# A change to a kernel

A Trainium2 kernel in raw Bass. Each change is traced through the code before it is run; then its result is given, and at the end why.

## The inputs

From the reference program:

~~~python
D_MODEL = 1024
BATCH = 1
SEQ = 256
DEPTH = 1
PLE_DIM = 256
EPS = 1e-6
GLA_HEADS = 4
GLA_DK = D_MODEL // 2 // GLA_HEADS
GLA_DV = D_MODEL // GLA_HEADS
GLA_RANK = 16
GLA_TAU = 16.0
GLA_CHUNK = 64
GLA_QK_W = GLA_HEADS * GLA_DK
GLA_V_W = GLA_HEADS * GLA_DV
ATT_GROUPS = ((128, 1), (512, 4), (2048, 16))
ATT_HEADS_PER_GROUP = 4
ATT_HEAD_DIM = 128
N_ATT_GROUPS = len(ATT_GROUPS)
N_ATT_HEADS = N_ATT_GROUPS * ATT_HEADS_PER_GROUP
ATT_W = ATT_HEADS_PER_GROUP * ATT_HEAD_DIM
ATT_BLOCK = 128
REL_BUCKETS = 32
REL_MAX_DIST = 2048
D_FF = 4 * D_MODEL
NEG_INF = -1e30
SPLIT_SIZES = (GLA_QK_W, GLA_QK_W, GLA_V_W, GLA_V_W, GLA_RANK,
               N_ATT_GROUPS * 3 * ATT_W, 2 * D_MODEL)
IN_COLS = sum(SPLIT_SIZES)
DEPTH_2 = 2
CHUNK = 64
N_MIXERS = 2
N_CONV_LAYERS = (DEPTH_2 + 1) // 2
N_MLA_LAYERS = DEPTH_2 // 2
D_FF_2 = 2816
FFN_RES_WEIGHT = 0.5
CONV_WIDTH = 31
N_HEADS = 8
QK_NOPE = 128
QK_ROPE = 64
V_HEAD = 128
Q_LORA = 512
KV_LORA = 256
Q_BLOCK = 128
def setup_inputs(seed=0):
    out = dict(first_inputs(seed))
    for name, value in second_inputs(seed + 1).items():
        if name != "x":
            out[name + "_2"] = value
    return out
def setup_inputs(seed=0):
    import zlib
    import numpy as np
    out = dict(_drawn_inputs(seed))
    spreads = {}
    factors = {'ln1': 3.483,
     'b_a': 3.555,
     'gla_gn': 7.559,
     'ln2': 3.054,
     'ln3': 54.508,
     'ffn_norm1_2': 5.117,
     'mix_norm_2': 4.343,
     'ffn_norm2_2': 5.973,
     'conv_norm_2': 4.15,
     'mla_q_norm_2': 8.0,
     'mla_kv_norm_2': 8.0,
     'final_norm_2': 8.084}
    for name, (base, spread) in spreads.items():
        noise = np.random.default_rng([zlib.crc32(name.encode()), seed]).standard_normal(out[name].shape)
        drawn = base * np.exp(spread * noise) if base else spread * noise
        out[name] = __import__('jax').numpy.asarray(drawn.astype(out[name].dtype))
    for name, factor in factors.items():
        out[name] = (out[name] * factor).astype(out[name].dtype)
    return out
~~~

## The kernel

This version passes the check below. Parts that the changes do not touch are left out, as marked.

~~~python
from contextlib import ExitStack
import numpy as np
import concourse.bass as bass
from concourse import mybir
F32 = mybir.dt.float32
F32R = mybir.dt.float32r
I32 = mybir.dt.int32
ACT = mybir.ActivationFunctionType
ALU = mybir.AluOpType
AX_X = mybir.AxisListType.X
P = 128
D = 1024
T = 256
NT = T // P
NC = D // P
# ... lines 16 to 22 left out
GLA_H, GLA_DK, GLA_DV, GLA_RANK, GLA_CHUNK = 4, 128, 256, 16, 64
GLA_QK, GLA_V = GLA_H * GLA_DK, GLA_H * GLA_DV
ATT_GROUPS = ((128, 1), (512, 4), (2048, 16))
ATT_G, ATT_H, HD = 3, 4, 128
ATT_W = ATT_H * HD
REL_BUCKETS, REL_MAX_DIST = 32, 2048
NEG = -1e30
FF1, FF2 = 4 * D, 2816
CONV_W = 31
MLA_H, NOPE, ROPE, VH, Q_LORA, KV_LORA = 8, 128, 64, 128, 512, 256
# ... lines 33 to 38 stand in the diff
GAINS = (("ln1", 8), ("ln2", 8), ("ln3", 8), ("gla_gn", 8), ("ln_f", 8), ("ffn_norm1_2", 16),
         ("mix_norm_2", 16), ("ffn_norm2_2", 16), ("conv_norm_2", 8), ("mla_q_norm_2", 4),
         ("mla_kv_norm_2", 2), ("final_norm_2", 8))
GAIN_AT, _n = {}, 0
for _name, _c in GAINS:
    GAIN_AT[_name] = _n
# ... lines 45 to 88 left out
def program(nc, a, out):
    with ExitStack() as ctx:
        def sb(name, shape, dt=F32):
            return ctx.enter_context(nc.sbuf_tensor(name, shape, dt))
        def sem(name):
            return ctx.enter_context(nc.semaphore(name))
        guard = nc.sbuf_tensor("plain", [P, 64, T], F32)
        plain = guard.__enter__()
        guard.__exit__(None, None, None)
        parts = sb("parts", [P, 32, 2, T], F32R)
# ... lines 99 to 106 left out
        t2, gated = work[:, 0:2, :], work[:, 2:4, :]
# ... lines 108 to 110 left out
        rstd = sb("rstd", [P, T])
        rstd2 = sb("rstd2", [P, T])
        root_tok = sb("root_tok", [P, NT])
        rstd_tok = sb("rstd_tok", [P, NT])
        ident = sb("ident", [P, P])
        ones = sb("ones", [P, P])
# ... lines 117 to 123 stand in the diff
        consts = sb("consts", [P, 2])
        blast = sb("blast", [P, 16])
        sbias = sb("sbias", [P, 2, ATT_G, T])
        logit = sb("logit", [P, 9 * P])
        probT = work[:, :, :].rearrange("p a b -> p (a b)")[:, 0:9 * P]
        wa2 = sbias[0:GLA_RANK + 1, 1, 0:2, :].rearrange("p a b -> p (a b)")
# ... lines 130 to 136 stand in the diff
        bias_dram = nc.dram_tensor("bias_rows", (ATT_G, ATT_H, BIAS_N), F32, kind="Internal").ap()
# ... lines 138 to 149 stand in the diff
            return plain[:, u:u + n, :].rearrange("p a b -> p (a b)")
        def bcast(ap, n):
            return ap.unsqueeze(1).to_broadcast([P, n, ap.shape[-1]])
        relout = flat(56, 5)[0:ATT_H, 0:ATT_G * BIAS_N]
        def rows(ap):
            return ap.rearrange("(k p) n -> p k n", p=P)
        def cols(ap, at=0, width=W):
# ... lines 157 to 184 left out
        for g in (2, 0, 1):
            at, u = COL_ATT + g * 3 * ATT_W, 24 + 12 * g
# ... lines 187 to 204 left out
        pw1 = a["conv_w_pw1_2"][0]
# ... lines 206 to 222 left out
        by = {p.name: p for p in phases}
# ... lines 224 to 243 left out
        after = {"w_out": "mlp1", "mlp2": "w_pg", "pw2": "ffn2_up0", "ffn1_down0": "pw1", "ffn2_down0": "ffn1_up1",
                 "ffn1_down1": "mla_a", "w_o": "ffn2_up1"}
        norms, pairs, sums = {}, {}, 0
        for name, n in (("w_in", 4), ("mlp1", 4), ("w_pg", 4), ("ln_f", 4), ("ffn1_up0", 4), ("pw1", 4), ("conv", 4),
# ... lines 248 to 250 left out
            pairs[name] = (sums, n)
            sums += n
        pair_of = {"w_out": "mlp1", "mlp2": "w_pg", "w_pp": "ln_f", "ffn1_down0": "pw1", "pw2": "ffn2_up0",
                   "ffn2_down0": "ffn1_up1", "ffn1_down1": "mla_a", "w_o": "ffn2_up1", "ffn2_down1": "final"}
        norm_at = {"gla_q": "w_in", "mlp1": "mlp1", "w_pg": "w_pg", "ffn1_up0": "ffn1_up0", "pw1": "pw1",
# ... lines 256 to 262 stand in the diff
                    probT[:, at + n:at + 3 * n], stat[:, 8 * par:8 * par + 6])
        def logit_banks(ng, par):
            if ng == 1:
                return misc[:, par, 0:P], misc[:, par, P:3 * P]
            return misc[:, 0, 0:ng * P], misc_flat[:, 512:512 + 2 * ng * P]
# ... lines 268 to 271 left out
        s_rows = sem("s_rows")
        s_setup = sem("s_setup")
        s_x = sem("s_x")
        s_p = sem("s_p")
# ... lines 276 to 281 stand in the diff
        used = sem("used")
        lohalf_done = sem("lohalf_done")
        val_done = sem("val_done")
        ready = sem("ready")
        gate_in = sem("gate_in")
        gate_out = sem("gate_out")
        new_x = sem("new_x")
        squared = sem("squared")
        summed = sem("summed")
        norm_sum = sem("norm_sum")
        norm_root = sem("norm_root")
        norm_read = sem("norm_read")
        kept = sem("kept")
        const_ready = sem("const_ready")
        dve = sem("dve")
        actq = sem("actq")
        pool = sem("pool")
        s_pe = sem("s_pe")
        s_dv = sem("s_dv")
        s_ac = sem("s_ac")
        order = {"pe": {}, "dv": {}, "ac": {}}
        def name_steps(engine, names):
            for n in names:
                order[engine][n] = len(order[engine]) + 1
        def one_ahead(first, others):
            names = [f"mla0.{first}"]
            for h in range(MLA_H):
# ... lines 309 to 331 stand in the diff
            e.wait_ge(s_dv, order["dv"][n])
        def ac_did(e, n):
            e.wait_ge(s_ac, order["ac"][n])
        def locate(s):
# ... lines 336 to 338 left out
        def _(sp):
            at = 0
            for name, n in GAINS:
                v = a[name]
# ... lines 343 to 349 stand in the diff
            sp.dma_start(posi, a["positions_2"][0].partition_broadcast(P)).then_inc(s_setup, 16)
            sp.dma_start(onehot, a["bias_c"].rearrange("b g j -> b (g j)")).then_inc(s_setup, 16)
            sp.dma_start(relrow[0:REL_BUCKETS, :], a["rel_bias"]).then_inc(s_setup, 16)
            sp.dma_start(wa2[0:GLA_RANK, :], a["w_a2"][0]).then_inc(s_setup, 16)
            sp.dma_start(wa2[GLA_RANK:GLA_RANK + 1, :], a["b_a"]).then_inc(s_setup, 16)
            def load(p, g, j, s0, i, per):
                if s0 >= RAW:
                    sp.wait_ge(lo_done, lin(s0 - RAW + 1, RING, i))
                kn = p.kns[j]
                if p.evac[0] in ("swiglu", "glu"):
                    where = (lin(g // 2, per // 2, i), g % 2)
                else:
                    where = lin(g, per, i)
# ... lines 363 to 368 stand in the diff
                        for g in groups:
                            for j in range(len(p.kns)):
                                load(p, g, j, p.block(g, j), None, 0)
                    else:
                        with sp.Fori(0, turns) as i:
# ... lines 374 to 377 left out
            sp.dma_start(out[0].rearrange("(t p) n -> p t n", p=P),
                         flat(0, 8).rearrange("p (t n) -> p t n", t=NT)).then_inc(s_out, 16)
            sp.wait_ge(s_out, 16)
# ... lines 381 to 385 left out
        def _(pe):
            mm = nc.tensor.matmul
            def product_group(p, g, i, per, first):
# ... lines 389 to 392 left out
                for j, kn in enumerate(p.kns):
# ... lines 394 to 415 left out
                    last.then_inc(used, 1)
            def norm_sum_step(name, width=2, token=False):
# ... lines 418 to 421 left out
                for c in range(2):
                    last = mm(misc[:, 3, 0:T], ones[:, :], acc[:, c, :], start=(c == 0), stop=(c == 1),
                              skip_group_check=True)
                if token:
                    for t in range(NT):
                        for c in range(2):
                            last = mm(misc[:, 3, T + t:T + t + 1], acc[:, c, t * P:(t + 1) * P], ones[:, 0:1],
                                      start=False, stop=(c == 1), skip_group_check=True)
                last.then_inc(norm_sum, 1)
# ... lines 431 to 441 stand in the diff
                          relrow[:, g * ATT_H:(g + 1) * ATT_H], onehot[:, g * BIAS_N:(g + 1) * BIAS_N],
                          start=True, stop=True)
            last.then_inc(s_pe, 1)
            pe.wait_ge(s_x, 16)
            xrow = flat(0, 8).rearrange("p (t n) -> p t n", t=NT)
            for q in range(4):
# ... lines 448 to 454 left out
                last.then_inc(s_pe, 1)
            def gla_step(k):
                if k == 0:
# ... lines 458 to 461 left out
                    last.then_inc(s_pe, 1)
                if k == 1:
# ... lines 464 to 469 left out
                    last.then_inc(s_pe, 1)
                if k == 2:
# ... lines 472 to 477 left out
                    last.then_inc(s_pe, 1)
# ... lines 479 to 482 left out
                    last.then_inc(s_pe, 1)
                if k == 3:
                    ac_did(pe, "ktok")
                    dv_did(pe, "attn")
                    for n in range(3):
# ... lines 488 to 490 left out
                        for h in range(GLA_H):
                            at = (n % 2) * 1024 + h * GLA_DV
# ... lines 493 to 496 left out
                        last.then_inc(s_pe, 1)
                if k == 4:
# ... lines 499 to 512 left out
                    last.then_inc(s_pe, 1)
                if k == 5:
# ... lines 515 to 519 left out
                    last.then_inc(s_pe, 1)
            def attend(name, step, ng, qk, value, bias, masked=0, par=0):
                l0, l1, p0, p1, _ = softmax_places(ng, par)
                if step == "qk":
                    o0, o1 = logit_banks(ng, par)
                    for g in range(ng):
                        for t, o in ((0, o0[:, g * P:(g + 1) * P]), (1, o1[:, g * T:(g + 1) * T])):
                            terms = qk(g)
                            for n, (q, k) in enumerate(terms):
                                mm(o, q[:, t * P:(t + 1) * P], k[:, 0:(t + 1) * P], start=(n == 0), stop=False,
                                   skip_group_check=True)
                            m = masked * t
                            last = mm(o[:, m:], flip[:, :], bias[:, g, (1 - t) * P + m:T], start=False, stop=True,
                                      skip_group_check=True)
                    last.then_inc(s_pe, 1)
                if step == "pT":
# ... lines 536 to 540 left out
                    last.then_inc(s_pe, 1)
                if step == "pv":
                    ac_did(pe, f"{name}.pT")
                    o = misc[:, 3, 0:T] if ng > 1 else ps[:, 0, par, 0:T]
                    for g in range(ng):
                        mm(o[:, 0:P], value(g, 0), p0[:, g * P:(g + 1) * P], start=(g == 0), stop=False,
                           skip_group_check=True)
# ... lines 548 to 552 left out
                    last.then_inc(s_pe, 1)
            def att_head(h, step):
                if step == "qk":
                    pe.wait_ge(s_bias[h % 2], 16 * (h // 2 + 1))
                    if h == 0:
                        pe.wait_ge(kept, by["att_v1"].kept0 + 2)
                        dv_did(pe, "og")
                if step == "pv" and h:
                    dv_did(pe, f"att{h - 1}.o")
# ... lines 562 to 567 stand in the diff
                if step == "pv" and h >= 2:
                    dv_did(pe, f"mla{h - 2}.o")
                r = (h % 2) * ROPE
                attend(f"mla{h}", step, 1,
                       lambda g: [(plain[:, 20 + h, :], plain[:, 32 + h, :]),
# ... lines 573 to 575 left out
            for p in phases:
                for groups, turns in p.segments():
# ... lines 578 to 582 left out
                    for g in groups:
# ... lines 584 to 592 left out
                        if p.name == "w_pg" and g == 2:
                            pe.wait_ge(s_p, 16)
                            for k in range(2):
                                for t in range(NT):
# ... lines 597 to 602 stand in the diff
                    gla_step(5)
# ... lines 604 to 616 stand in the diff
                    norm_sum_step("ckv", token=True)
                if p.name == "ukv_v":
                    pe.wait_ge(kept, by["ukv_v"].kept0 + 4)
                    for n in range(2):
# ... lines 621 to 623 left out
                        last.then_inc(s_pe, 1)
                    mm(misc[:, 2, 0:T], ropec[:, 1:1 + P], plain[:, 6, :], start=True, stop=True).then_inc(s_pe, 1)
# ... lines 626 to 638 left out
            last.then_inc(s_pe, 1)
        @block.scalar
        def _(act):
            act_fn = nc.scalar.activation
            mine = [0]
            def step(ins):
                mine[0] += 1
                ins.then_inc(actq, 1)
                act.wait_ge(actq, mine[0])
            sides = [0]
            def settle():
                sides[0] += 1
                act.wait_ge(s_ac, sides[0])
            def round_block(p, g, j, s0, i):
                slot, kn = s0 % RING, p.kns[j]
                act.wait_ge(raw_landed[s0 % RAW], lin(landed[s0], 16 * RING // RAW, i))
                if s0 >= RING:
                    act.wait_ge(used, lin(s0 - RING + 1, RING, i))
# ... lines 657 to 666 left out
            def take_lohalf(p, g, i, per):
                G = p.group0 + g
                nch = p.width // P
                act.wait_ge(used, lin(p.block(g, len(p.kns) - 1) + 1, RING if i is not None else 0, i))
                if G >= 2:
                    act.wait_ge(val_done, lin(G - 1, per, i))
                nc.scalar.copy(lohalf[:, G % 2, 0:nch, :], ps[:, G % 2, 0:nch, T:2 * T]).then_inc(lohalf_done, 1)
            def square_pair(name, c, src):
                q = pairs[name][0] + c
                act.wait_ge(new_x, q + 1)
                if q >= 2:
                    act.wait_ge(summed, q - 1)
                act_fn(sq[:, q % 2, :, :], src, ACT.Square).then_inc(squared, 1)
            def norm_step(name, features=D, token=False):
# ... lines 681 to 685 left out
                if token:
                    last = act_fn(root_tok[:, :], misc[:, 3, T:T + NT], ACT.Sqrt, bias=consts[:, 0:1],
                                  scale=1.0 / features)
                last.then_inc(norm_root, 1)
            def evacuate(p, g, i, per):
                kind = p.evac[0]
                take_lohalf(p, g, i, per)
                if kind == "func":
                    n = p.gate0 + g
                    act.wait_ge(gate_in, n + 1)
                    act_fn(units(p.evac[2] + 2 * g, 2), t1[:, :, :], p.evac[1]).then_inc(gate_out, 1)
# ... lines 697 to 705 left out
            def gla_step(k):
                if k == 0:
                    dv_did(act, "abs")
                    step(act_fn(flat(28, 4), flat(28, 4), ACT.Exp, scale=-1.0))
                    nc.scalar.activation(flat(28, 4), flat(28, 4), ACT.Ln, bias=1.0).then_inc(s_ac, 1)
                    settle()
                if k == 1:
                    dv_did(act, "b")
                    act_fn(flat(40, 4), flat(36, 4), ACT.Exp)
                    act_fn(flat(44, 4), flat(36, 4), ACT.Exp, scale=-1.0).then_inc(s_ac, 1)
# ... lines 716 to 718 left out
                    act_fn(flat(48, 4), flat(48, 4), ACT.Exp).then_inc(s_ac, 1)
                    settle()
                if k == 2:
                    pe_did(act, "koutT")
                    dv_did(act, "gla_in")
                    nc.scalar.copy(flat(40, 4), misc_flat[:, 1024:2048]).then_inc(s_ac, 1)
                    settle()
                if k == 4:
                    pe_did(act, "o")
                    nc.scalar.copy(flat(24, 8), misc_flat[:, :]).then_inc(s_ac, 1)
                    settle()
                if k == 5:
                    pe_did(act, "osum")
                    act_fn(flat(44, 4), misc_flat[:, 0:1024], ACT.Sqrt, bias=consts[:, 0:1], scale=1.0 / GLA_DV
                           ).then_inc(s_ac, 1)
                    settle()
            def attend(name, ng, what, par=0):
                l0, l1, p0, p1, st = softmax_places(ng, par)
                if what == "exp":
# ... lines 738 to 740 left out
                    act_fn(l1, o1, ACT.Exp, bias=st[:, 3:4], accum_out=st[:, 5:6]).then_inc(s_ac, 1)
                    settle()
                if what == "pT":
# ... lines 744 to 746 left out
                    nc.scalar.copy(p1, o1).then_inc(s_ac, 1)
# ... lines 748 to 755 left out
            act_fn(cos[:, :], rstd[:, :], ACT.Sin, scale=-0.5, bias=consts[:, 1:2]).then_inc(s_ac, 1)
            settle()
            for p in phases:
                for groups, turns in p.segments():
# ... lines 760 to 766 left out
                    for g in groups:
# ... lines 768 to 771 left out
                        if p.name == "gates" and g % 2 == 1:
                            attend(f"att{g // 2}", ATT_G, "exp")
                        if (p.name == "gates" and g % 2 == 0 and g) or (p.name == "y_gla" and g == 0):
                            attend(f"att{g // 2 - 1 if g else 3}", ATT_G, "pT")
# ... lines 776 to 787 stand in the diff
                    gla_step(5)
                if p.name == "w_pp":
                    norm_step("ln_f")
# ... lines 791 to 802 stand in the diff
                if p.name == "ukv_v":
                    attend("mla0", 1, "exp", 0)
                    for h in range(MLA_H):
                        if h + 1 < MLA_H:
# ... lines 807 to 810 left out
        def _(v):
            vec = nc.vector
            TT, TS, STT = vec.tensor_tensor, vec.tensor_scalar, vec.scalar_tensor_tensor
            mine = [0]
            loop = [None, 0]
            def step(ins):
                mine[0] += 1
                ins.then_inc(dve, 1)
                v.wait_ge(dve, lin(mine[0], loop[1], loop[0]))
            def done(name, ins):
                ins.then_inc(s_dv, 1)
                v.wait_ge(s_dv, order["dv"][name])
            def keep(p, g, ins):
                ins.then_inc(kept, 1)
                v.wait_ge(kept, p.kept0 + g + 1)
            def rest_block(p, g, j, s0, i):
                slot, kn = s0 % RING, p.kns[j]
                v.wait_ge(hi_done, lin(s0 + 1, RING, i))
# ... lines 829 to 838 left out
            def split_gained(dst, src, at, n):
                for c in range(n):
                    ins = TS(dst[:, c, 0, :], src[:, c, :], gain[:, at + c:at + c + 1], None, ALU.mult)
# ... lines 842 to 845 left out
            def split(dst, src, n):
                step(vec.tensor_copy(dst[:, :, 0, :], src))
                TT(dst[:, :, 1, :], src, dst[:, :, 0, :].bitcast(F32), ALU.subtract).then_inc(ready, n)
            def norm_step(name, dst=rstd, token=False):
# ... lines 850 to 852 left out
                vec.reciprocal(dst[:, :], root[:, :]).then_inc(norm_read, 1)
# ... lines 854 to 860 left out
            def evacuate(p, g, i, per):
# ... lines 862 to 866 left out
                if kind == "keep":
                    r = rstd2 if p.name in ("ukv_nope",) else rstd
                    scale = p.evac[2] if len(p.evac) > 2 else 1.0
                    keep(p, g, STT(units(p.evac[1] + 2 * g, nch), val[:, 0:nch, :], scale, bcast(r[:, :], nch),
                                   ALU.mult, ALU.mult))
                if kind == "keep_sq":
                    name, c = ("cq" if g < 2 else "ckv"), g % 2
                    TT(units(2 * g, 2), val[:, :, :], r2, ALU.mult).then_inc(new_x, 1)
                    v.wait_ge(new_x, pairs[name][0] + c + 1)
                if kind == "keep_tok":
                    for t in range(NT):
                        ins = TS(plain[:, p.evac[1] + 2 * g + t, :], val[:, t, :], rstd_tok[:, t:t + 1], None, ALU.mult)
                    keep(p, g, ins)
                if kind == "func":
# ... lines 881 to 883 left out
                    TT(t1[:, :, :], val[:, :, :], r2, ALU.mult).then_inc(gate_in, 1)
                    v.wait_ge(gate_in, n + 1)
                if kind in ("swiglu", "glu") and g % 2 == 0:
                    n = p.gate0 + g // 2
                    v.wait_ge(gate_out, lin(n, per // 2, i))
                    TT(t1[:, :, :], val[:, :, :], r2, ALU.mult).then_inc(gate_in, 1)
                    v.wait_ge(gate_in, lin(n + 1, per // 2, i))
                if kind in ("swiglu", "glu") and g % 2 == 1:
                    n, c = p.gate0 + g // 2, lin(g - 1, per, i)
                    if kind == "glu":
# ... lines 894 to 900 stand in the diff
                if kind == "relu2":
                    c = lin(2 * g, 2 * per, i)
                    step(STT(t2[:, :, :], val[:, :, :], 0.0, val[:, :, :], ALU.max, ALU.mult))
                    split(parts[:, bass.ds(c, 2), :, :], t2[:, :, :], 2)
                if kind == "times":
                    v.wait_ge(gate_out, by["gates"].gate0 + 8)
# ... lines 907 to 914 left out
                if kind == "resid":
# ... lines 916 to 920 left out
                    STT(xs, val[:, :, :], p.evac[1], xs, ALU.mult, ALU.add).then_inc(new_x, 1)
                    v.wait_ge(new_x, pairs[pair_of[p.name]][0] + g + 1)
                    if p.evac[2] is not None:
                        split_gained(xa[:, 2 * g:2 * g + 2, :, :], xs, p.evac[2] + 2 * g, 2)
                if kind == "ple":
                    v.wait_ge(gate_out, by["w_pg"].gate0 + 4)
                    xs = x[:, 2 * g:2 * g + 2, :]
# ... lines 928 to 933 stand in the diff
                    pe_did(v, "z")
                    done("z", vec.tensor_copy(flat(24, 4), misc_flat[:, 0:1024]))
                    done("abs", STT(flat(28, 4), flat(24, 4), -1.0, flat(24, 4), ALU.mult, ALU.max))
                    ac_did(v, "log")
# ... lines 938 to 956 left out
                if k == 3:
# ... lines 958 to 960 left out
                    for n in (1, 2):
                        pe_did(v, f"upd{n}")
                        for h in range(GLA_H):
                            at = (n % 2) * 1024 + h * GLA_DV
                            ins = STT(plain[:, 52 + n * 4 + h, :], plain[:, 48 + n * 4 + h, :],
# ... lines 966 to 971 left out
                if k == 5:
                    v.wait_ge(gate_out, by["hr"].gate0 + 4)
# ... lines 974 to 978 left out
                    for c in range(NC):
                        at = GAIN_AT["gla_gn"] + c
                        ins = STT(units(16 + c)[:, 0, :], units(24 + c)[:, 0, :], gain[:, at:at + 1],
                                  units(16 + c)[:, 0, :], ALU.mult, ALU.mult)
                    done("og", ins)
            def attend(name, ng, what, dst=None, par=0):
# ... lines 985 to 991 left out
                if what == "norm":
# ... lines 993 to 995 left out
                    done(f"{name}.norm", TS(l1, l1, st[:, 1:2], None, ALU.mult))
                if what == "o":
                    pe_did(v, f"{name}.pv")
                    done(f"{name}.o", vec.tensor_copy(dst, misc[:, 3, 0:T] if ng > 1 else ps[:, 0, par, 0:T]))
# ... lines 1000 to 1008 stand in the diff
            done("rel", vec.tensor_copy(relout[:, 2 * BIAS_N:3 * BIAS_N], misc[0:ATT_H, 3, 0:BIAS_N]))
            for c in range(4):
                pe_did(v, f"xT{c}")
                vec.tensor_copy(x[:, 2 * c:2 * c + 2, :], misc[:, c, :].rearrange("p (k t) -> p k t", k=2)
                                ).then_inc(new_x, 1)
                v.wait_ge(new_x, c + 1)
# ... lines 1015 to 1033 left out
            step(TS(cos[:, :], ang, -2.0, 1.0, ALU.mult, ALU.add))
            done("setup", vec.tensor_copy(sin[:, :], turn))
            for p in phases:
                if p.name == "y_gla":
                    split(parts[:, 12:16, :, :], units(16, 4), 4)
# ... lines 1039 to 1045 stand in the diff
                        per_turn = {"relu2": 2 * 4, "swiglu": 2 * 2}[p.evac[0]]
                        with v.Fori(0, turns) as i:
                            loop[:] = [i, per_turn]
                            for g in groups:
# ... lines 1050 to 1056 left out
                    for g in groups:
                        for j in range(len(p.kns)):
                            ahead(p, g, j, None)
                        if g == 0 and p.name in norm_at:
                            norm_step(norm_at[p.name], token=p.name == "ha")
                        if p.name == "w_pg" and g == 2:
                            pe_did(v, "pT")
# ... lines 1064 to 1073 stand in the diff
                            h = g // 2 - 1 if g else 3
                            attend(f"att{h}", ATT_G, "o", plain[:, 60 + h, :])
                            if h == 3:
                                split(parts[:, 24:28, :, :], units(60, 4), 4)
# ... lines 1078 to 1081 left out
                if p.name == "w_pp":
                    norm_step("ln_f")
                    for c in range(4):
                        xs = x[:, 2 * c:2 * c + 2, :]
                        step(TT(t2[:, :, :], xs, bcast(rstd[:, :], 2), ALU.mult))
                        at = GAIN_AT["ln_f"] + 2 * c
                        TS(x[:, 2 * c, :], t2[:, 0, :], gain[:, at:at + 1], None, ALU.mult)
                        TS(x[:, 2 * c + 1, :], t2[:, 1, :], gain[:, at + 1:at + 2], None, ALU.mult
                           ).then_inc(new_x, 1)
                        v.wait_ge(new_x, pairs["ffn1_up0"][0] + c + 1)
# ... lines 1092 to 1127 stand in the diff
                    done("cqn", vec.tensor_copy(stat[:, 6:7], consts[:, 0:1]))
                    norm_step("ckv", rstd2, token=True)
                    split_gained(parts[:, 8:10, :, :], units(4, 2), GAIN_AT["mla_kv_norm_2"], 2)
                    done("ckvn", vec.tensor_copy(stat[:, 6:7], consts[:, 0:1]))
                if p.name == "ukv_v":
                    for n in range(2):
# ... lines 1134 to 1138 left out
                        ins = TT(q, q, t1[:, :, :], ALU.add)
# ... lines 1140 to 1158 left out
            for c in range(NC):
                at = GAIN_AT["final_norm_2"] + c
                ins = STT(plain[:, 8 + c, :], x[:, c, :], gain[:, at:at + 1], rstd[:, :], ALU.mult, ALU.mult)
# ... lines 1162 to 1165 left out
        def _(pl):
            gp = nc.gpsimd
            mine = [0]
            def step(ins):
                mine[0] += 1
                ins.then_inc(pool, 1)
                pl.wait_ge(pool, mine[0])
            step(gp.memset(ident[:, :], 0.0))
            step(gp.affine_select(out=ident[:, :], in_=ident[:, :], compare_op=ALU.not_equal, fill=1.0, base=0,
                                  pattern=[[-1, P]], channel_multiplier=1))
            step(gp.memset(flip[:, :], 0.0))
            step(gp.affine_select(out=flip[:, :], in_=flip[:, :], compare_op=ALU.not_equal, fill=1.0,
                                  base=1 - P, pattern=[[1, P]], channel_multiplier=1))
            step(gp.memset(relrow[REL_BUCKETS:REL_BUCKETS + 1, :], 1.0))
            step(gp.memset(consts[:, 0:1], EPS))
            step(gp.memset(consts[:, 1:2], TWO_PI / 4))
            step(gp.memset(ha, 1.0))
            step(gp.memset(tri[:, :], 1.0 / 16.0))
# ... lines 1184 to 1190 stand in the diff
                    pl.dma_start(bias_dram.rearrange("g h j -> h g j"), relout.rearrange("h (g j) -> h g j", g=ATT_G)
                                 ).then_inc(s_rel, 16)
                    pl.wait_ge(s_rel, 16)
                    pe_did(pl, "z")
                    for h in range(ATT_H):
                        if h >= 2:
                            dv_did(pl, f"att{h - 2}.max")
# ... lines 1198 to 1203 stand in the diff
                                 ).then_inc(s_p, 16)
                if norms[name] >= 1:
                    pl.wait_ge(norm_sum, norms[name])
                for c in range(n):
                    q = q0 + c
                    pl.wait_ge(squared, q + 1)
                    if c == 0:
                        gp.tensor_copy(acc[:, :, :], sq[:, q % 2, :, :]).then_inc(summed, 1)
                    else:
                        pl.wait_ge(summed, q)
                        gp.tensor_tensor(acc[:, :, :], acc[:, :, :], sq[:, q % 2, :, :], ALU.add).then_inc(summed, 1)
# ... lines 1215 to 1242 left out
~~~

## The check

Each version is built for the chip and then run in the instruction-level simulator with its race detector on. The run must end, and the outputs must be finite and agree with the reference within bounds. A version can fail by a data race, a semaphore race, a deadlock, NaN or inf, wrong values, a read of memory that it has not written, or a refusal by the build. The simulator fills memory that was never written with NaN and refuses most reads of bytes that still belong to an earlier tile.

## Change 1, to the kernel above

~~~diff
--- before.py
+++ after.py
@@ -33,6 +33,9 @@
 MLA_CHUNK = 64
 ROPE_THETA = 10000.0
 BIAS_N = 384
+UPAD = T + CONV_W + 1
+SHIFTED = T + 4 * 7
+SHIFTS = 16 * 16
 COL_HA = 2 * GLA_QK + 2 * GLA_V
 COL_ATT = COL_HA + GLA_RANK
 COL_GATE = COL_ATT + ATT_G * 3 * ATT_W
@@ -117,7 +120,8 @@
         tri = sb("tri", [P, P])
         flip = sb("flip", [P, P])
         gain = sb("gain", [P, GAIN_N])
-        taps = sb("taps", [P, NC, CONV_W])
+        taps = sb("taps", [P, 2 * P])
+        quad = sb("quad", [P, 32])
         ropec = sb("ropec", [P, 1 + P])
         cos = sb("cos", [P, T])
         sin = sb("sin", [P, T])
@@ -130,7 +134,7 @@
         ha = sbias[0:32, 1, 2, :]
         stat = sb("stat", [P, 16])
         gain_rows = logit[0:GAIN_N, 0:P]
-        dw_rows = logit[0:CONV_W, P:P + D]
+        dw_rows = sbias[:, 0, 0, :]
         relrow = t1[0:REL_BUCKETS + 1, 0, 0:ATT_G * ATT_H]
         onehot = probT[0:REL_BUCKETS + 1, :]
         posi = t1[:, 1, :].bitcast(I32)
@@ -138,12 +142,6 @@
         ps = ctx.enter_context(nc.psum_tensor("ps", [P, 2, 2, 512], F32))
         misc = ctx.enter_context(nc.psum_tensor("misc", [P, 4, 512], F32))
         misc_flat = misc[:, :, :].rearrange("p a b -> p (a b)")
-        def diag(c, j):
-            n = (c - 5) * CONV_W + j
-            if n < 9:
-                return logit[:, n * P:(n + 1) * P]
-            n -= 9
-            return plain[:, 18 + n // 2, (n % 2) * P:(n % 2 + 1) * P]
         def units(u, n=1):
             return plain[:, u:u + n, :]
         def flat(u, n=1):
@@ -256,7 +254,11 @@
                    "ffn2_up0": "ffn2_up0", "ffn1_up1": "ffn1_up1", "mla_a": "mla_a", "ffn2_up1": "ffn2_up1",
                    "ha": "w_in"}
         del norm_at["gla_q"]
-        upad = flat(0, 9)[:, 0:NC * (T + CONV_W - 1)].rearrange("p (c t) -> p c t", c=NC)
+        upad = flat(8, 5)[:, 0:4 * UPAD].rearrange("p (s c t) -> p s c t", s=2, c=2)
+        def shifted(i):
+            return flat(13 + 9 * (i % 2), 9)[:, 0:8 * SHIFTED].rearrange("p (c q t) -> p c q t", c=2, q=4)
+        def conv_w(c):
+            return flat(44 + 4 * c if c < 5 else 31 + 4 * (c - 5), 4).rearrange("p (m q n) -> p m q n", m=8, q=4)
         def softmax_places(ng, par):
             n, at = ng * P, par * 3 * P
             return (logit[:, at:at + n], logit[:, at + n:at + 3 * n], probT[:, at:at + n],
@@ -276,6 +278,9 @@
         s_rel = sem("s_rel")
         s_bias = [sem(f"s_bias{b}") for b in range(2)]
         s_out = sem("s_out")
+        s_dw = sem("s_dw")
+        s_shift = [sem(f"s_shift{b}") for b in range(2)]
+        conv_w_ready = sem("conv_w_ready")
         raw_landed = [sem(f"raw_landed{i}") for i in range(RAW)]
         hi_done = sem("hi_done")
         lo_done = sem("lo_done")
@@ -309,23 +314,24 @@
                 names += [f"mla{h + 1}.{first}"] if h + 1 < MLA_H else []
                 names += [f"mla{h}.{s}" for s in others]
             return names
-        name_steps("pe", ["gainT", "tapsT", "rel"] + [f"xT{c}" for c in range(4)]
+        name_steps("pe", ["gainT", "rel"] + [f"xT{c}" for c in range(4)]
                    + ["z", "cum", "scores", "koutT", "upd0", "upd1", "upd2", "o", "osum", "att0.qk"]
                    + [n for h in range(3) for n in (f"att{h}.pT", f"att{h}.pv", f"att{h + 1}.qk")]
-                   + ["att3.pT", "att3.pv", "pT", "conv5", "conv6", "conv7", "rope_q0", "rope_q1", "rope_k"]
+                   + ["att3.pT", "att3.pv", "pT", "tapsT", "conv0", "conv1", "conv2", "conv3", "rope_q0", "rope_q1", "rope_k"]
                    + one_ahead("qk", ("pT", "pv")) + ["outT"])
         mla_dv = ["mla0.max"]
         for h in range(MLA_H):
             mla_dv += [f"mla{h + 1}.max"] if h + 1 < MLA_H else []
             mla_dv += [f"mla{h}.norm"] + ([f"mla{h - 1}.o"] if h else [])
-        name_steps("dv", ["gain", "taps", "rel", "trig", "setup", "z", "abs", "log", "b", "blast", "gla_in", "attn"]
+        name_steps("dv", ["gain", "rel", "trig", "setup", "z", "abs", "log", "b", "blast", "gla_in", "attn"]
                    + ["st0", "st1", "st2", "osq", "og"]
                    + [f"att{h}.{s}" for h in range(ATT_H) for s in ("max", "norm", "o")]
-                   + ["ple_free", "lnf", "glu", "conv", "convn", "cqn", "ckvn", "rope_q", "rope_k"]
+                   + ["ple_free", "taps", "lnf", "glu0", "glu1", "glu2", "glu3"] + [f"convn{i}" for i in range(4)]
+                   + ["cqn", "ckvn", "rope_q", "rope_k"]
                    + mla_dv + ["mla7.o", "final", "out"])
         name_steps("ac", ["trig", "log", "expb", "expd", "ktok", "o", "oroot"]
                    + [f"att{h}.{s}" for h in range(ATT_H) for s in ("exp", "pT")]
-                   + ["diag5", "diag6", "diag7", "conv"] + one_ahead("exp", ("pT",)))
+                   + ["conv0", "conv1", "conv2", "conv3"] + one_ahead("exp", ("pT",)))
         def pe_did(e, n):
             e.wait_ge(s_pe, order["pe"][n])
         def dv_did(e, n):
@@ -343,7 +349,6 @@
                 v = v if len(v.shape) == 1 else v.rearrange("a n -> (a n)")
                 sp.dma_start(gain_rows[at:at + n, :], v.rearrange("(c p) -> c p", p=P)).then_inc(s_rows, 16)
                 at += n
-            sp.dma_start(dw_rows, a["conv_w_dw_2"][0]).then_inc(s_rows, 16)
             sp.dma_start(flat(0, 8).rearrange("p (t n) -> p t n", t=NT),
                          a["x"][0].rearrange("(t p) n -> p t n", p=P)).then_inc(s_x, 16)
             sp.dma_start(ropec[:, :], a["rope_c"]).then_inc(s_setup, 16)
@@ -363,6 +368,15 @@
                 pieces = p.src(where, p.k0[j], kn)
                 for c, n, src in pieces:
                     sp.dma_start(raw[:, s0 % RAW, 0:kn, c:c + n], src).then_inc(raw_landed[s0 % RAW], 16)
+                if p.name in ("pw1", "pw2") and (s0 - by["pw1"].block0) % 4 == 2 and s0 >= by["pw1"].block0 + 10:
+                    n = (s0 - by["pw1"].block0 - 10) // 4
+                    dv_did(sp, f"glu{n}")
+                    if n >= 2:
+                        pe_did(sp, f"conv{n - 2}")
+                    for h in range(4):
+                        for q in range(4):
+                            sp.dma_start(shifted(n)[32 * h:32 * h + 32, :, q, :],
+                                         upad[32 * q:32 * q + 32, n % 2, :, h:h + SHIFTED]).then_inc(s_shift[n % 2], 16)
             for p in phases:
                 for groups, turns in p.segments():
                     if turns is None:
@@ -431,11 +445,8 @@
             def transpose_to(dst, src, n=P):
                 return nc.tensor.transpose(dst, src, ident[0:n, 0:n])
             pe.wait_ge(const_ready, 1)
-            pe.wait_ge(s_rows, 16 * (len(GAINS) + 1))
+            pe.wait_ge(s_rows, 16 * len(GAINS))
             transpose_to(ps[:, 0, 0, 0:GAIN_N], gain_rows, GAIN_N).then_inc(s_pe, 1)
-            for c in range(NC):
-                last = transpose_to(ps[:, 0, 1, c * 32:c * 32 + CONV_W], dw_rows[:, c * P:(c + 1) * P], CONV_W)
-            last.then_inc(s_pe, 1)
             pe.wait_ge(s_setup, 16 * 6)
             for g in range(ATT_G):
                 last = mm(ps[0:ATT_H, 1, g % 2, 0:BIAS_N] if g < 2 else misc[0:ATT_H, 3, 0:BIAS_N],
@@ -562,6 +573,16 @@
                 attend(f"att{h}", step, ATT_G, lambda g: [(plain[:, 24 + 12 * g + h, :], plain[:, 28 + 12 * g + h, :])],
                        lambda g, t: plain[:, 32 + 12 * g + 2 * (h // 2) + t, (h % 2) * P:(h % 2) * P + P],
                        sbias[:, h % 2, :, :])
+            def conv_pair(i):
+                pe.wait_ge(s_shift[i % 2], SHIFTS * (i // 2 + 1))
+                pe.wait_ge(conv_w_ready, 5 if i < 2 else NC)
+                for c in range(2):
+                    for m in range(8):
+                        for q in range(4):
+                            last = mm(misc[32 * q:32 * q + 32, i, c * T:(c + 1) * T], conv_w(2 * i + c)[:, m, q, :],
+                                      shifted(i)[:, c, q, 4 * m:4 * m + T], start=(m == 0), stop=(m == 7),
+                                      skip_group_check=True)
+                last.then_inc(s_pe, 1)
             def mla_head(h, step):
                 if step == "qk" and h == 0:
                     dv_did(pe, "rope_k")
@@ -597,6 +618,13 @@
                                     last = transpose_to(misc[:, 0, k * T + t * P:k * T + (t + 1) * P],
                                                         plain[:, 40 + t, k * P:(k + 1) * P])
                             last.then_inc(s_pe, 1)
+                        if p.name == "w_pg" and g == 3:
+                            pe.wait_ge(s_dw, 16 * 16)
+                            for h in range(2):
+                                last = transpose_to(misc[:, 1, h * P:(h + 1) * P], dw_rows[:, h * P:(h + 1) * P])
+                            last.then_inc(s_pe, 1)
+                        if p.name == "pw1" and g in (3, 5, 7):
+                            conv_pair(g // 2 - 1)
                 if p.name == "hr":
                     gla_step(4)
                 if p.name == "att_q2":
@@ -604,13 +632,7 @@
                 if p.name == "w_pp":
                     norm_sum_step("ln_f")
                 if p.name == "pw1":
-                    dv_did(pe, "glu")
-                    for c in range(5, NC):
-                        ac_did(pe, f"diag{c}")
-                        for j in range(CONV_W):
-                            last = mm(misc[:, c - 5, 0:T], diag(c, j), upad[:, c, j:j + T],
-                                      start=(j == 0), stop=(j == CONV_W - 1), skip_group_check=True)
-                        last.then_inc(s_pe, 1)
+                    conv_pair(3)
                     norm_sum_step("conv")
                 if p.name == "mla_kr":
                     norm_sum_step("cq")
@@ -776,12 +798,8 @@
                         evacuate(p, g, None, 0)
                         if p.name == "hr":
                             gla_step(g)
-                        if p.name == "pw1" and g in (1, 3, 5):
-                            c = 5 + g // 2
-                            for j in range(CONV_W):
-                                last = act_fn(diag(c, j), ident[:, :], ACT.Copy, scale=taps[:, c, j:j + 1])
-                            last.then_inc(s_ac, 1)
-                            settle()
+                        if p.name == "pw1" and g in (4, 6):
+                            square_pair("conv", g // 2 - 2, units(g - 4, 2))
                 if p.name == "hr":
                     gla_step(4)
                 if p.name == "att_q2":
@@ -791,12 +809,13 @@
                     for c in range(4):
                         square_pair("ffn1_up0", c, x[:, 2 * c:2 * c + 2, :])
                 if p.name == "pw1":
-                    for c in range(4):
-                        square_pair("conv", c, units(10 + 2 * c, 2))
+                    for c in (2, 3):
+                        square_pair("conv", c, units(2 * c, 2))
                     norm_step("conv")
-                    dv_did(act, "convn")
-                    act_fn(units(10, 8), units(10, 8), ACT.Silu).then_inc(s_ac, 1)
-                    settle()
+                    for i in range(4):
+                        dv_did(act, f"convn{i}")
+                        act_fn(units(2 * i, 2), units(2 * i, 2), ACT.Silu).then_inc(s_ac, 1)
+                        settle()
                 if p.name == "mla_kr":
                     norm_step("cq", Q_LORA)
                     norm_step("ckv", KV_LORA, token=True)
@@ -894,7 +913,10 @@
                         step(TT(t2[:, :, :], val[:, :, :], r2, ALU.mult))
                     v.wait_ge(gate_out, lin(n + 1, per // 2, i))
                     if kind == "glu":
-                        step(TT(upad[:, g - 1:g + 1, CONV_W - 1:], t2[:, :, :], gated[:, :, :], ALU.mult))
+                        if g >= 5:
+                            v.wait_ge(s_shift[g // 2 % 2], SHIFTS)
+                        done(f"glu{g // 2}", TT(upad[:, g // 2 % 2, :, CONV_W - 1:CONV_W - 1 + T], t2[:, :, :],
+                                                gated[:, :, :], ALU.mult))
                     else:
                         step(TT(t2[:, :, :], val[:, :, :], gated[:, :, :], ALU.mult))
                         split(parts[:, bass.ds(c, 2), :, :], t2[:, :, :], 2)
@@ -928,6 +950,10 @@
                     step(TT(t2[:, :, :], val[:, :, :], units(2 * g, 2), ALU.mult))
                     TT(xs, xs, t2[:, :, :], ALU.add).then_inc(new_x, 1)
                     v.wait_ge(new_x, pairs[pair_of[p.name]][0] + g + 1)
+            def conv_out(i):
+                pe_did(v, f"conv{i}")
+                vec.tensor_copy(units(2 * i, 2), misc[:, i, :].rearrange("p (k t) -> p k t", k=2)).then_inc(new_x, 1)
+                v.wait_ge(new_x, pairs["conv"][0] + i + 1)
             def gla_step(k):
                 b3 = flat(36, 4).rearrange("p (h c t) -> p h c t", h=GLA_H, c=4)
                 if k == 0:
@@ -1000,9 +1026,6 @@
             v.wait_ge(const_ready, 1)
             pe_did(v, "gainT")
             done("gain", vec.tensor_copy(gain[:, :], ps[:, 0, 0, 0:GAIN_N]))
-            pe_did(v, "tapsT")
-            done("taps", vec.tensor_copy(taps[:, :, :], ps[:, 0, 1, 0:256].rearrange("p (c j) -> p c j", c=NC)
-                                         [:, :, 0:CONV_W]))
             pe_did(v, "rel")
             vec.tensor_copy(relout[:, 0:BIAS_N], ps[0:ATT_H, 1, 0, 0:BIAS_N])
             vec.tensor_copy(relout[:, BIAS_N:2 * BIAS_N], ps[0:ATT_H, 1, 1, 0:BIAS_N])
@@ -1039,7 +1062,8 @@
                     split(parts[:, 18:22, :, :], units(20, 4), 4)
                 if p.name == "pw1":
                     v.wait_ge(used, p.block0)
-                    step(vec.memset(upad[:, :, 0:CONV_W - 1], 0.0))
+                    vec.memset(upad[:, :, :, CONV_W - 1 + T:UPAD], 0.0)
+                    step(vec.memset(upad[:, :, :, 0:CONV_W - 1], 0.0))
                 for groups, turns in p.segments():
                     if turns is not None:
                         base = mine[0]
@@ -1064,10 +1088,15 @@
                             done("ple_free", vec.tensor_copy(units(44, 2), misc[:, 0, :].rearrange(
                                 "p (k t) -> p k t", k=2)))
                             split(parts[:, 16:18, :, :], units(44, 2), 2)
+                        if p.name == "w_pg" and g == 3:
+                            pe_did(v, "tapsT")
+                            done("taps", vec.tensor_copy(taps[:, :], misc[:, 1, 0:2 * P]))
                         if p.name == "gates" and g % 2 == 1:
                             attend(f"att{g // 2}", ATT_G, "max")
                             attend(f"att{g // 2}", ATT_G, "norm")
                         evacuate(p, g, None, 0)
+                        if p.name == "pw1" and g in (4, 6):
+                            conv_out(g // 2 - 2)
                         if p.name == "hr":
                             gla_step(g)
                         if (p.name == "gates" and g % 2 == 0 and g) or (p.name == "y_gla" and g == 0):
@@ -1092,36 +1121,19 @@
                         split_gained(xa[:, 2 * c:2 * c + 2, :, :], xs, GAIN_AT["ffn_norm1_2"] + 2 * c, 2)
                     done("lnf", vec.tensor_copy(stat[:, 6:7], consts[:, 0:1]))
                 if p.name == "pw1":
-                    done("glu", vec.tensor_copy(stat[:, 6:7], consts[:, 0:1]))
-                    for some in ((0, 1, 2), (3, 4)):
-                        for j in range(CONV_W):
-                            for c in some:
-                                o = plain[:, 10 + c, :]
-                                if j:
-                                    v.wait_ge(dve, mine[0] - len(some) + 1)
-                                    ins = STT(o, upad[:, c, j:j + T], taps[:, c, j:j + 1], o, ALU.mult, ALU.add)
-                                else:
-                                    ins = TS(o, upad[:, c, 0:T], taps[:, c, 0:1], None, ALU.mult)
-                                mine[0] += 1
-                                ins.then_inc(dve, 1)
-                        v.wait_ge(dve, mine[0])
-                        if some[0] == 0:
-                            vec.tensor_copy(stat[:, 8:9], consts[:, 0:1]).then_inc(new_x, 1)
-                    pe_did(v, "conv5")
-                    vec.tensor_copy(plain[:, 15, :], misc[:, 0, 0:T]).then_inc(new_x, 1)
-                    pe_did(v, "conv7")
-                    vec.tensor_copy(units(16, 2), misc[:, 1:3, 0:T]).then_inc(new_x, 1)
-                    vec.tensor_copy(stat[:, 9:10], consts[:, 0:1]).then_inc(new_x, 1)
-                    v.wait_ge(new_x, pairs["conv"][0] + 4)
-                    done("conv", vec.tensor_copy(stat[:, 6:7], consts[:, 0:1]))
+                    conv_out(2)
+                    conv_out(3)
                     norm_step("conv")
-                    for c in range(NC):
-                        at = GAIN_AT["conv_norm_2"] + c
-                        ins = STT(plain[:, 10 + c, :], plain[:, 10 + c, :], gain[:, at:at + 1], rstd[:, :],
-                                  ALU.mult, ALU.mult)
-                    done("convn", ins)
-                    ac_did(v, "conv")
-                    split(parts[:, 16:24, :, :], units(10, 8), 8)
+                    for i in range(5):
+                        if i < 4:
+                            for c in (2 * i, 2 * i + 1):
+                                at = GAIN_AT["conv_norm_2"] + c
+                                ins = STT(plain[:, c, :], plain[:, c, :], gain[:, at:at + 1], rstd[:, :],
+                                          ALU.mult, ALU.mult)
+                            done(f"convn{i}", ins)
+                        if i:
+                            ac_did(v, f"conv{i - 1}")
+                            split(parts[:, 14 + 2 * i:16 + 2 * i, :, :], units(2 * i - 2, 2), 2)
                 if p.name == "mla_kr":
                     norm_step("cq")
                     split_gained(parts[:, 4:8, :, :], units(0, 4), GAIN_AT["mla_q_norm_2"], 4)
@@ -1184,7 +1196,16 @@
             step(gp.affine_select(out=tri[:, :], in_=tri[:, :], compare_op=ALU.is_ge, fill=0.0, base=0,
                                   pattern=[[1, P]], channel_multiplier=-1))
             step(gp.memset(tri[0:GLA_CHUNK, GLA_CHUNK:P], 0.0))
+            step(gp.memset(quad[:, :], 0.0))
+            for q in range(4):
+                step(gp.affine_select(out=quad[:, :], in_=quad[:, :], compare_op=ALU.not_equal, fill=1.0,
+                                      base=-32 * q, pattern=[[-1, 32]], channel_multiplier=1))
             gp.memset(ones[:, :], 1.0).then_inc(const_ready, 1)
+            def conv_weights(c):
+                tq = taps[:, c // 4 * P:(c // 4 + 1) * P].rearrange("p (m g) -> p m g", m=8)
+                tq = tq[:, :, 4 * (c % 4):4 * (c % 4) + 4].unsqueeze(3).to_broadcast([P, 8, 4, 32])
+                gp.tensor_tensor(conv_w(c), quad[:, :].unsqueeze(1).unsqueeze(1).to_broadcast([P, 8, 4, 32]), tq,
+                                 ALU.mult).then_inc(conv_w_ready, 1)
             for name, (q0, n) in pairs.items():
                 if name == "mlp1":
                     dv_did(pl, "rel")
@@ -1198,6 +1219,23 @@
                         src = bass.AP(bias_dram.tensor, h * BIAS_N,
                                       [[1, P], [ATT_H * BIAS_N, ATT_G], [1, T]])
                         pl.dma_start(sbias[:, h % 2, :, :], src).then_inc(s_bias[h % 2], 16)
+                if name == "w_pg":
+                    pe_did(pl, "att3.qk")
+                    step(gp.memset(dw_rows, 0.0))
+                    dw = a["conv_w_dw_2"][0].rearrange("j (h g c) -> h g j c", h=2, c=32)
+                    for h in range(2):
+                        for m in range(8):
+                            n = min(4, CONV_W - 4 * m)
+                            pl.dma_start(dw_rows[16 * m:16 * m + 16, h * P:h * P + 32 * n].rearrange(
+                                "g (j c) -> g j c", j=n), dw[h, :, 4 * m:4 * m + n, :]).then_inc(s_dw, 16)
+                if name == "pw1":
+                    dv_did(pl, "taps")
+                    for c in range(5):
+                        conv_weights(c)
+                if name == "conv":
+                    pl.wait_ge(used, by["pw1"].block0)
+                    for c in range(5, NC):
+                        conv_weights(c)
                 if name == "ln_f":
                     pl.wait_ge(used, by["w_pg"].block0)
                     pl.dma_start(plain[:, 40:42, :], a["p"][0, 0].rearrange("(t p) n -> p t n", p=P)
~~~

### Trace

1. The diff, in order.
   - Constants: UPAD=288, SHIFTED=284, SHIFTS=256.
   - `taps` becomes [P,256], `quad` [P,32] is new, and `dw_rows` moves from `logit` to `sbias[:,0,0,:]`. `diag` goes.
   - `upad` moves to units 8-12; `shifted` and `conv_w` are new views of `plain`.
   - Semaphores `s_dw`, `s_shift[2]` and `conv_w_ready` are new; the step names change.
   - SP loses the `dw_rows` load and gains 16 shift DMAs per pair, inside `load`.
   - PE: `tapsT` moves to w_pg g=3; `conv_pair` writes misc bank i.
   - ACT: diag copies go; squares and Silu run per pair.
   - DVE: glu writes a two-slot `upad`, `conv_out` is new, and the STT chain goes.
   - Pool: `quad`, the tap DMAs and `conv_weights`.

2. Extents. `upad`: 4*288=1152 of 5*256=1280 columns, units 8-12. `shifted`: 8*284=2272 of 2304, units 13-21 and 22-30. `conv_w`: 8*4*32=1024, four units each; c=0..4 take 44-63 and c=5..7 take 31-42. Convolution outputs take units 0-7. Nothing overlaps. SBUF growth is 1024+128-992=160 bytes per partition; the total cannot be formed from the printed lines.

3. Tap layout. `dw` is "j (h g c)" with h=2, c=32, hence g=16. A DMA puts tap 4m+j, channel h*512+g*32+c at partition 16m+g, column h*128+32j+c. For m=7, n=min(4,31-28)=3, so columns 96-127 of each half on partitions 112-127 keep the memset zero. After the transpose, `taps[32j+c, h*128+16m+g]`. `conv_weights(c)` picks half c//4 and g=4*(c%4)+q, which is channel c*128+32q+c'. `quad[p,n]` is 1 where p-n-32*jj=0 for some jj. The product therefore holds tap 4m+jj on a diagonal. Correct.

4. Convolution arithmetic. `shifted[32h+c',c,q,t]=upad[32q+c',c,t+h]`. The matmul sums w[4m+h]*u[t+4m+h] into partition 32q+n, which is the old upad[t+j] sum. The last slice is 28:284, inside 284. The last upad column reached by a DMA is h=3: 3:287 of 288. Is any byte unwritten? Columns 0-29 and 286-287 are memset and 30-285 are written by glu, in both slots. The first memset carries no increment, but DVE is strict FIFO by the Trainium skill's tensor-engine page, and `done("glu0")` comes later on the same engine. Closed.

5. Matmul legality. K=128, M=32, output start partition 32q, N=256, fp32 operands. The Trainium skill's TensorE page allows column tile starts 0/32/64/96. Starts: for each c, m=0 sets `start` in each quadrant; c=1's start clears bits of bank i in that quadrant after all eight m of c=0 finished. The PSUM page says the clear touches bits and not data, and quadrants are independent. No partial sum is lost.

6. `dw_rows` lifetime. Pool waits `pe_did(pl,"att3.qk")`; head 2, the last printed user of slot 0, came earlier on PE, and its bias DMA was awaited there. The memset goes through `step`, then 16 DMAs of 16 give 256; PE waits `16*16`. Head 3 sits in slot 1. `s_rows` falls to `16*len(GAINS)` along with the removed DMA. MLA's bias lines are left out.

7. `tapsT` writes misc bank 1 in w_pg g=3; DVE copies it after `pe_did`. `conv_pair(1)` reuses bank 1 after `conv_w_ready>=5`, which Pool reaches only after `dv_did(pl,"taps")`. Bank 0 was read for "ple_free", earlier on DVE than "taps", so `conv_pair(0)` is ordered too.

8. `conv_w` writes. Units 44-63: DVE's split of units(44,2) precedes "taps" on the FIFO engine. Units 31-42 overlap 40-41 (the `p` rows); Pool waits `used >= by["pw1"].block0`, past the w_pg transposes. Pairs 0 and 1 use c=0..3 with count 5; pairs 2 and 3 wait for 8. `pairs` visits pw1 and then conv, so both batches are issued.

9. Shift DMAs. Assume two blocks per group, as the `% 4` implies (block sizes are left out). Blocks 10, 14, 18, 22 give n=0..3; pw1 holds 0-15 and pw2 16-23. Each batch is 16*16=256. PE waits 256, 256, 512, 512. Can batch 2 satisfy a wait meant for batch 0? Batch 2 follows `glu2`, which itself waits `s_shift[0]>=256`; every increment of batch 0 has arrived by then. `shifted(n)` is reused only after `conv{n-2}`, and `upad` slot 0 only after batch 0 landed. No semaphore race.

10. Deadlock. At g=3 PE waits for batch 0, after load 10, which needs glu0 (groups 0 and 1). At g=5, load 14 needs glu1. At g=7, load 18 needs glu2 and conv0. DVE's `conv_out(0)` follows g=4's evacuation, after PE's conv0; `conv_out(1)` follows g=6, after conv1. For conv3, load 22 needs `lo_done` through block 22-RAW while DVE stands in `conv_out(3)`. That turns on RAW and the depth of `ahead`, both left out: look-ahead past block 15 plus RAW must reach 7. The offset of 10 is consistent with such a depth, but no printed line proves it.

11. Bank 3. `conv_pair(3)` writes misc bank 3; the pw1 root read of that bank precedes `rstd`, hence glu3, hence the shift. `norm_sum_step("conv")` needs the four sums, hence square 3, hence `conv_out(3)`'s finished read. Ordered.

12. Norm and Silu. ACT squares units(0,2) at g=4 and units(2,2) at g=6, then 4-5 and 6-7; `new_x` rises once per `conv_out`. DVE rescales in place after `norm_step`, which follows all squares. Convn0..3, ACT conv0..3 and the splits into parts 16-17 through 22-23 raise `ready` 4*2=8, as before. Name lists: DV taps, lnf, glu0-3, convn0-3; PE pT, tapsT, conv0-3; AC conv0-3. All match program order.

13. Weighing. Layout, counts, bank reuse and names agree. The riskiest new access is the reuse of `upad` slot 0 by glu2, closed by `v.wait_ge(s_shift[g // 2 % 2], SHIFTS)`. What remains is the unseen look-ahead at block 22, where a shortfall would be a deadlock. The forecast is a pass.

Verdict before the run: it passes the check (chance of passing: 77 in 100).

### Result

The version deadlocked.

~~~text
DeadlockException: Deadlock detected!
simulate(): machine quiescent with 6 timeline(s) still parked — deadlock:
  Core 0: PL waits for PE, PE waits for PL.
  The program has branches, so an instruction said to be still to come may never run.
  Core 0: PL is stuck at I-14788 (EventSemaphore, just before kernel.py:1249): norm_sum (Sem127) is 2 and must be >= 3. PE I-4476 (Matmult, kernel.py:437) would add 1, but comes 2 instructions after I-4474, where PE is stuck; 11 more instructions would add to it.
  Core 0: PE is stuck at I-4474 (EventSemaphore, just before kernel.py:437): summed (Sem126) is 11 and must be >= 12. PL I-14789 (TensorCopy, kernel.py:1249) would add 1, but comes 1 instruction after I-14788, where PL is stuck; 38 more instructions would add to it.
  Core 0: DVE is stuck at I-12757 (Reciprocal, kernel.py:872): norm_root (Sem128) is 2 and must be >= 3. ACT I-10075 (Activation, kernel.py:707) would add 1, but comes 1 instruction after I-10074, where ACT is stuck; 11 more instructions would add to it.
  Core 0: ACT is stuck at I-10074 (EventSemaphore, just before kernel.py:707): norm_sum (Sem127) is 2 and must be >= 3. PE I-4476 (Matmult, kernel.py:437) would add 1, but comes 2 instructions after I-4474, where PE is stuck; 11 more instructions would add to it.
  Core 0: SP is stuck at I-465 (DMACopy, kernel.py:370): lo_done (Sem117) is 169 and must be >= 170. DVE I-12766 (TensorTensor, kernel.py:848) would add 1, but comes 6 instructions after I-12757, where DVE is stuck; 266 more instructions would add to it.
~~~

## Trying a fix

The message shows a missing completion. PE waits for `summed` at 12, `pairs["w_pg"]` ending there; it is 11. PL waits for `norm_sum` at 3, before the copy of "ln_f". That place comes after the twelfth add in PL's program order, whose waits have been passed, so the add was issued but has not completed. ACT, DVE and SP wait behind PE's sum; the sixth parked timeline is not named. Up to this place the change's only late addition on Pool is the `w_pg` block: a memset and 16 `pl.dma_start` calls that Pool never waits for, ahead of the adds and of the `p` load. Their software-generated descriptors likely hold up the Pool engine or its ring. The repair keeps the memset on Pool and issues the tap loads from SP, after a semaphore from the memset.

~~~diff
--- before.py
+++ after.py
@@ -280,4 +280,5 @@
         s_out = sem("s_out")
         s_dw = sem("s_dw")
+        dw_clear = sem("dw_clear")
         s_shift = [sem(f"s_shift{b}") for b in range(2)]
         conv_w_ready = sem("conv_w_ready")
@@ -369,4 +370,12 @@
                 for c, n, src in pieces:
                     sp.dma_start(raw[:, s0 % RAW, 0:kn, c:c + n], src).then_inc(raw_landed[s0 % RAW], 16)
+                if p.name == "w_pg" and g == 0 and j == 0:
+                    sp.wait_ge(dw_clear, 1)
+                    dw = a["conv_w_dw_2"][0].rearrange("j (h g c) -> h g j c", h=2, c=32)
+                    for h in range(2):
+                        for m in range(8):
+                            n = min(4, CONV_W - 4 * m)
+                            sp.dma_start(dw_rows[16 * m:16 * m + 16, h * P:h * P + 32 * n].rearrange(
+                                "g (j c) -> g j c", j=n), dw[h, :, 4 * m:4 * m + n, :]).then_inc(s_dw, 16)
                 if p.name in ("pw1", "pw2") and (s0 - by["pw1"].block0) % 4 == 2 and s0 >= by["pw1"].block0 + 10:
                     n = (s0 - by["pw1"].block0 - 10) // 4
@@ -1222,11 +1231,5 @@
                 if name == "w_pg":
                     pe_did(pl, "att3.qk")
-                    step(gp.memset(dw_rows, 0.0))
-                    dw = a["conv_w_dw_2"][0].rearrange("j (h g c) -> h g j c", h=2, c=32)
-                    for h in range(2):
-                        for m in range(8):
-                            n = min(4, CONV_W - 4 * m)
-                            pl.dma_start(dw_rows[16 * m:16 * m + 16, h * P:h * P + 32 * n].rearrange(
-                                "g (j c) -> g j c", j=n), dw[h, :, 4 * m:4 * m + n, :]).then_inc(s_dw, 16)
+                    gp.memset(dw_rows, 0.0).then_inc(dw_clear, 1)
                 if name == "pw1":
                     dv_did(pl, "taps")
~~~

Pool again issues only the DMAs it issued before the change, so the adds run as they did. SP waits for a memset that needs only `att3.qk` and the adds of "mlp1", both before the w_pg loads. `s_dw` still reaches 256 from 16 loads. The link from Pool's loads to the stalled add is inferred, not shown. A further deadlock at block 22 of the shift loads may also be hidden behind it. Chance of passing: 50 in 100.

The patched version passed the check.

The patched version passed, but the try's cause is wrong: "the add was issued but has not completed" is false, since that add was never emitted, and the run shows nothing of a stalled Pool engine or ring. The patch cures the fault, because moving the tap loads to SP also takes `n` out of Pool's loop. SP's own `n` is set anew before any later use. It gives up issuing these loads from Pool and adds `dw_clear`, neither of which the fault called for: another name for the piece count in Pool's loop would remove the same fault. The patched version was not run on a chip.

## Why change 1 failed

The cycle comes from one reused Python name. Pool's loop is `for name, (q0, n) in pairs.items():`, and its tail runs `for c in range(n):` to add n squared pairs into `acc`. Change 1 puts `n = min(4, CONV_W - 4 * m)` inside that loop, under `if name == "w_pg":`. The last trip, m=7, leaves n = min(4, 31-28) = 3, while `pairs["w_pg"]` holds 4.

So Pool emits c = 0, 1, 2 for w_pg and goes on to ln_f. The first three norms raise `summed` to 4+4+3 = 11 instead of 12. The wait for the third norm sum counts an add that is not in the program, and no reordering of DMAs could supply it.

The deciding rule is Python's: assigning a loop variable changes it for the rest of that iteration. Before the change nothing printed in this loop assigned n. A chip run (not run) would hang as well: the missing increment is absent from the program, and the Trainium skill's page on debugging hangs lists unsatisfiable semaphore waits as a cause.

The trace in hindsight. Step 3 worked out the decisive value, "For m=7, n=min(4,31-28)=3", and used it only for the tap layout. It did not ask what else reads n afterwards. Step 6 counted the DMAs of the same block, and step 8 used the order of `pairs`, but no step visited Pool's `for c in range(n):` after the insertion. That the loop still ran four times for w_pg was assumed.

Step 10 looked for a deadlock, but only around the shift loads and pw1; this one comes earlier, in the w_pg norm. Its open concern about block 22 is not what stopped the run, and the patched version keeps those lines and passes. Step 12 checked names and `ready` counts but not `summed`. Step 13's statement that the counts agree is therefore false for `summed`, and its forecast of a pass was wrong.

The try took the twelfth add as emitted because the source loop appears to emit it. PL's place in the code and a `summed` of 11 left two readings: an add without completion, or an add that does not exist. Reading n through the iteration decides between them from printed lines alone, with no guess about descriptors.

To carry over. When code is inserted into a Python loop that emits instructions, check each name it assigns against every read of that name that can follow in the same scope before the name is set again, the loop's own variables included, and recount the increments emitted after it.
